# A change to a kernel

A Trainium2 kernel in raw Bass. Each change is traced through the code before it is run; then its result is given, and at the end why.

## The inputs

From the reference program:

~~~python
D_MODEL = 1024
BATCH = 1
SEQ = 512
DEPTH = 2
HEAD_DIM = 64
BLOCK = 128
EPS = 1e-6
NEG = -1e30
A_HEADS = 8
A_KV_HEADS = 2
IDX_HEADS = 8
IDX_DIM = 64
TOPK_MAX = 256
LRU_WIDTH = 512
LRU_BLOCKS = 8
CONV_WIDTH = 4
LRU_C = 8.0
C_HEADS = 8
Q_LORA = 256
KV_LORA = 128
QK_NOPE = 64
QK_ROPE = 32
V_DIM = 64
ROPE_THETA = 10000.0
D_HEADS = 8
D_KV_HEADS = 2
WINDOW = 128
N_BRANCH = 4
BRANCH_WIDTH = 512
N_ALIBI = A_HEADS + D_HEADS
D_FF = 2816
IN_SPLITS = (A_HEADS * HEAD_DIM, A_KV_HEADS * HEAD_DIM, A_KV_HEADS * HEAD_DIM,
             IDX_HEADS * IDX_DIM, IDX_DIM, IDX_HEADS,
             LRU_WIDTH, LRU_WIDTH,
             Q_LORA, KV_LORA + QK_ROPE,
             D_HEADS * HEAD_DIM, D_KV_HEADS * HEAD_DIM, D_KV_HEADS * HEAD_DIM,
             N_BRANCH * D_MODEL)
IN_WIDTH = sum(IN_SPLITS)
kernel_name = "hybrid_gated_dsa_rglru_mla_swa_macaron"
gather_rows = jax.vmap(lambda rows, idx: rows[idx])
~~~

The reference program's inputs, by name, type and shape:

~~~text
x: float32 [1, 512, 1024]
c: float32 [1, 1024]
w_ada: float32 [2, 1024, 9216]
b_ada: float32 [2, 9216]
norm_g: float32 [2, 6, 1024]
ffn1_w_in: float32 [2, 1024, 5632]
ffn1_w_out: float32 [2, 2816, 1024]
w_in: float32 [2, 1024, 7656]
conv_w: float32 [2, 4, 512]
conv_b: float32 [2, 512]
lru_wa: float32 [2, 8, 64, 64]
lru_ba: float32 [2, 512]
lru_wx: float32 [2, 8, 64, 64]
lru_bx: float32 [2, 512]
lru_lambda: float32 [2, 512]
mla_g_q: float32 [2, 256]
mla_g_kv: float32 [2, 128]
mla_w_uq: float32 [2, 256, 768]
mla_w_ukv: float32 [2, 128, 1024]
swa_sinks: float32 [2, 8]
w_branch: float32 [2, 4, 512, 1024]
w_out: float32 [2, 1024, 1024]
ffn2_w_in: float32 [2, 1024, 5632]
ffn2_w_out: float32 [2, 2816, 1024]
~~~

## The kernel

This version passes the check below. Parts that the changes do not touch are left out, as marked.

~~~python
from contextlib import ExitStack
import numpy as np
import concourse.bass as bass
from concourse import mybir
F32 = mybir.dt.float32
F32R = mybir.dt.float32r
ALU = mybir.AluOpType
ACT = mybir.ActivationFunctionType
AX_X = mybir.AxisListType.X
P = 128
DEPTH, D, T, FF = 2, 1024, 512, 2816
KD = D // P
TB = T // P
FT = FF // P
HEADS, HD = 8, 64
# ... lines 16 to 26 left out
RING, LEAD = 4, 3
# ... lines 28 to 37 left out
VTOK_BANK = {"D": 7, "A": 3}
# ... lines 39 to 43 left out
S_SLOTS, PT_SLOTS = 4, 3
# ... lines 45 to 47 left out
        for it in units:
# ... lines 49 to 80 left out
    first = list(quarters([("in", "dq", j) for j in range(4)] + [("in", "aq", j) for j in range(4)] +
                        [("in", "ak", 0), ("in", "av", 0)]))
# ... lines 83 to 108 left out
MIXER = list(mixer_schedule())
BRANCHES = ["C", "D", "A", "B"]
# ... lines 111 to 114 left out
UNIT_KINDS = ("in", "uq", "ukv", "gate", "branch", "out")
MIX_UNITS = [it for it in MIXER if it[0] in UNIT_KINDS]
# ... lines 117 to 124 left out
FFN_UNITS = 2 * FT + FT
U_FFN = (0, FFN_UNITS + len(MIX_UNITS))
U_MIX = FFN_UNITS
UNITS = 2 * FFN_UNITS + len(MIX_UNITS)
U_OF = {it: U_MIX + i for i, it in enumerate(MIX_UNITS)}
# ... lines 130 to 138 left out
def ends(l, n):
    return l == DEPTH - 1 and n == 2
class Signal:
    def __init__(self, sem, per_layer, start=0):
        self.sem, self.per_layer, self.start = sem, per_layer, start
    def at(self, l, n):
        return l * self.per_layer + (self.start + n)
def trunk_kernel(nc, stream, ada, ada0, pars, par0, cvec, ccol, consts, mixc, lruw, x_in, out):
    with ExitStack() as ctx:
        base = 16512
        marks = {}
        def at(name, shape, dt, where):
            return nc.alloc_sbuf_tensor_at(name, shape, dt, offset=base + where)
        K = 1024
        x = at("x", [P, TB, D], F32, 0)
        hH = at("h_high", [P, KD, T], F32R, 16 * K)
        hL = at("h_low", [P, KD, T], F32R, 32 * K)
        xn = at("x_norm", [P, KD, T], F32, 32 * K)
        raw = at("w_raw", [P, RING, 1024], F32, 48 * K)
# ... lines 158 to 163 stand in the diff
        tanh_g = at("tanh_gate", [P, 2, T], F32, Z0)
        act = at("ffn_act", [P, 2, T], F32, Z0 + 4 * K)
        X0 = Z0 + 8 * K
        ada_raw = at("ada_raw", [P, 2, 1024], F32, X0)
        silu_c = at("silu_c", [P, D], F32, X0 + 8 * K)
        ada_start = at("ada_start", [P, 2 * KD, D], F32, M0)
        c_row = at("c_row", [P, D], F32, M0 + 64 * K)
        silu_start = at("silu_start", [P, D], F32, M0 + 68 * K)
        x_start = at("x_start", [P, TB, D], F32, M0 + 72 * K)
# ... lines 173 to 178 left out
        hu_act = at("h_full_act", [P, 2, 2 * P], F32, Z0 + 4 * K)
# ... lines 180 to 182 left out
        hu = at("h_full", [P, 2, 2 * P], F32, X0 + 10 * K)
        yH = [at(f"y_high{i}", [P, 4, T], F32R, M0 + 16 * K * i) for i in range(2)]
        yL = [at(f"y_low{i}", [P, 4, T], F32R, M0 + 16 * K * i + 8 * K) for i in range(2)]
# ... lines 186 to 238 left out
        ident = tiny("ident", P)
# ... lines 240 to 245 left out
        vecA = tiny("vec_scale", KD)
# ... lines 247 to 265 left out
        bank = [ctx.enter_context(nc.psum_tensor(f"bank{i}", [P, T], F32)) for i in range(8)]
# ... lines 267 to 269 left out
        hi_ready = [sig(f"hi_ready{i}", 0) for i in range(RING)]
        lo_ready = [sig(f"lo_ready{i}", 0, 1) for i in range(RING)]
        unit_done = [sig(f"unit_done{i}", 0, 1) for i in range(RING)]
# ... lines 273 to 299 left out
        NB = 3
        CN = 3
# ... lines 302 to 320 left out
        xn_ready = sig("x_norm_ready", TB * NB, TB)
        hua_ready = sig("h_full_act_ready", KD * NB)
        tr_ready = sig("h_t_ready", KD * NB)
        hu_ready = sig("h_full_ready", KD * NB)
        hh_ready = sig("h_high_ready", 2 * KD * NB + CN)
        h_ready = sig("h_ready", 2 * KD * NB + CN)
# ... lines 327 to 373 left out
        sp_exp = sig("softplus_exp", 1)
        sp_in = sig("softplus_in", 1)
        lru_params = sig("lru_params", 1)
# ... lines 377 to 391 stand in the diff
            eng.wait_ge(lo_ready[slot].sem, lo_ready[slot].at(0, n + i + 1))
            return slot
# ... lines 394 to 411 stand in the diff
                eng.wait_ge(y_done.sem, y_done.at(l, (TB - 1) * n + tb + 1))
            else:
                wait_unit(eng, l, u_last)
        block = ctx.enter_context(nc.Block())
        @block.sync
        def _(sp):
# ... lines 418 to 420 left out
            sp.dma_start(ident[:, :], consts[:, 0:P]).then_inc(consts_in.sem, 16)
            for tb in range(TB):
                sp.dma_start(x[:, tb], x_in[:, tb]).then_inc(x_loaded[tb].sem, 16)
            for g in range(KD):
                sp.dma_start(ada_start[:, 2 * g:2 * g + 2], ada0[:, 2 * g:2 * g + 2]).then_inc(ada_start_in[g].sem, 16)
                if g == 0:
                    for u in range(LEAD):
                        sp.dma_start(raw[:, u], stream[u]).then_inc(raw_full[u].sem, 16)
            sp.dma_start(raw[:, LEAD], stream[LEAD]).then_inc(raw_full[LEAD].sem, 16)
            sp.dma_start(ones[:, :], consts[:, P:2 * P]).then_inc(late_in.sem, 16)
            sp.dma_start(all_par[:, :, :], pars).then_inc(late_in.sem, 16)
            def load_unit(l, u, i=0):
# ... lines 433 to 436 left out
                src = stream[bass.ds(l * UNITS + u + RING * i, 1)]
                sp.dma_start(raw[:, slot], src.rearrange("a p n -> p (a n)")).then_inc(raw_full[slot].sem, 16)
            def load_ada(s, src, l, n):
                sp.wait_ge(ada_used.sem, ada_used.at(l, n + s - 1))
                sp.dma_start(ada_raw[:, s % 2], src.rearrange("a b p n -> p (a b n)")).then_inc(
# ... lines 442 to 525 left out
        def _(pool):
# ... lines 527 to 548 left out
            for l in range(DEPTH):
                for f in range(2):
                    def turn(i):
                        for pp in range(2):
                            pool.wait_ge(ffn_hi.sem, ffn_hi.at(l, f * FT + 2 * i + pp + 1))
                            m = bass.ds(2 * i + pp, 1)
                            pool.tensor_tensor(fL[:, m, :], act[:, pp:pp + 1, :], fH[:, m, :].bitcast(F32),
                                               ALU.subtract).then_inc(ffn_lo.sem, 1)
# ... lines 557 to 566 left out
        def bank_of(it):
            return bank[{"ckv": 2, "misc": 3}.get(it[1], U_BANK[it] % 2)]
        def evict(s, l, it, dst, scale=1.0):
            wait_unit(s, l, U_OF[it])
            s.activation(dst, bank_of(it)[:, :], ACT.Copy, scale=scale).then_inc(u_evicted.sem, 1)
        def merged_high(s, l, m0):
            for m in (m0, m0 + 1):
                s.wait_ge(merged_ready.sem, merged_ready.at(l, m + 1))
                s.activation(mH[:, m], merged[:, m], ACT.Copy).then_inc(mhi_ready.sem, 1)
        def merged_low(v, l, m0):
            for m in (m0, m0 + 1):
                v.wait_ge(mhi_ready.sem, mhi_ready.at(l, m + 1))
                op = v.tensor_tensor(mL[:, m], merged[:, m], mH[:, m].bitcast(F32), ALU.subtract)
            op.then_inc(mlo_ready.sem, 1)
        def scalar_mixer(s, l, split_high, squares_0):
# ... lines 582 to 588 stand in the diff
                    if name == "cq":
                        evict(s, l, it, latent[:, j])
                        if j == 1:
                            split_high(s, l, U_OF[it] + LEAD)
                    elif name == "ckv":
                        evict(s, l, it, latent[:, 2])
                    elif name == "misc":
                        for i in range(CN):
# ... lines 597 to 600 left out
                        wait_unit(s, l, U_OF[it])
# ... lines 602 to 628 left out
                elif kind == "gate":
# ... lines 630 to 635 left out
                    if use is not None:
                        s.wait_ge(v_evicted.sem, v_evicted.at(l, use + 1))
                    wait_unit(s, l, U_OF[it])
# ... lines 639 to 642 left out
                elif kind == "cnorm":
                    for j in range(CN):
                        s.wait_ge(u_ready.sem, u_ready.at(l, j + 1))
                        s.activation(yH[0][:, j], tu[:, j % 2], ACT.Copy).then_inc(hh_ready.sem, 1)
# ... lines 647 to 735 left out
                elif kind == "scan":
                    j = it[1]
                    s.wait_ge(yb_ready.sem, yb_ready.at(l, j + 1))
                    s.activation(yH[Y_OF["B"]][:, j], lru_v[:, j], ACT.Copy).then_inc(yhi_ready.sem, 1)
# ... lines 740 to 745 left out
        def _(s):
# ... lines 747 to 760 left out
            def x_norm(l, n, tb):
                s.wait_ge(rsx_ready.sem, rsx_ready.at(l, TB * n + tb + 1))
                s.activation(xn[:, :, tb * P:(tb + 1) * P], x[:, tb].rearrange("p (k n) -> p k n", k=KD), ACT.Copy,
                             scale=rsx[:, tb:tb + 1]).then_inc(xn_ready.sem, 1)
            def closing(l, n, u_last):
                for tb in range(TB):
                    s.drain()
                    wait_y(s, l, n, tb, u_last)
                    s.activation(junk[:, 0], bank[tb][:, :], ACT.Square, accum_out=ssq1[:, tb:tb + 1]
                                 ).then_inc(ssq1_ready.sem, 1)
                    if ends(l, n):
# ... lines 772 to 828 stand in the diff
            s.wait_ge(consts_in.sem, 16 * 4)
            s.activation(skt[:, KD:2 * KD], skt[:, 0:KD], ACT.Tanh, scale=0.5).then_inc(c_tanh.sem, 1)
            s.activation(silu_start[:, :], c_row[:, :], ACT.Tanh, scale=0.5).then_inc(c_tanh.sem, 1)
# ... lines 832 to 838 left out
            for tb in range(2):
                s.activation(x_start[:, tb], x[:, tb], ACT.Copy, scale=rsx[:, tb:tb + 1]).then_inc(start_xn[0].sem, 1)
            split_high(s, 0, 0)
            for j in range(KD):
# ... lines 843 to 846 left out
                s.activation(tu[:, j % 2], bank[4 + j % 4][:, :], ACT.Identity, scale=vecA[:, j:j + 1],
                             bias=mod[:, 7 * KD + j:7 * KD + j + 1]).then_inc(start_hu.sem, 1)
                s.wait_ge(start_hu.sem, j + 1)
                s.activation(hH[:, j], tu[:, j % 2], ACT.Copy).then_inc(start_hh.sem, 1)
# ... lines 851 to 854 left out
            for l in range(DEPTH):
                if l > 0:
                    opening(l, -1, U_FFN[0])
                for f in range(2):
                    u0 = U_FFN[f]
                    def turn(i, first=False):
                        for pp in range(2):
# ... lines 862 to 864 left out
                            wait_unit(s, l, u0 + 2 * pp, i)
                            s.wait_ge(pair_done.sem, pair_done.at(l, m - 1))
                            s.activation(tanh_g[:, pp], bank[2 * pp][:, :], ACT.Tanh, scale=0.5
                                         ).then_inc(gate_tanh.sem, 1)
                            split_high(s, l, u0 + 2 * pp + 1 + LEAD, i)
                            s.wait_ge(pair_done.sem, pair_done.at(l, m + 1))
                            s.activation(fH[:, bass.ds(2 * i + pp, 1), :], act[:, pp:pp + 1, :], ACT.Copy
                                         ).then_inc(ffn_hi.sem, 1)
                    turn(0, True)
                    with s.Fori(1, FT // 2) as i:
                        turn(i)
                    if f == 0:
# ... lines 877 to 883 stand in the diff
                    closing(l, n, u0 + FFN_UNITS - 1)
                    if f == 0:
                        opening(l, 0, U_MIX)
                        scalar_mixer(s, l, split_high, squares_0)
                        closing(l, 1, U_OF[("out", KD - 1)])
                        opening(l, 1, U_FFN[1])
# ... lines 890 to 921 left out
        def vector_mixer(v, l, diagonal, normalise, gain_build, gains_0):
            kept = None
            for it in MIXER:
                kind = it[0]
                if kind in UNIT_KINDS and kept is not None:
                    split_low(v, l, kept)
# ... lines 928 to 934 stand in the diff
                    v.wait_ge(pv_done.sem, pv_done.at(l, STEPS))
                    v.memset(rx[:, :, 0:PAD], 0.0).then_inc(pads_ready.sem, 1)
                elif kind == "cstats":
                    v.wait_ge(sq_used.sem, sq_used.at(l, CN))
                    v.tensor_scalar(ms[:, 0:TB], bank[7][:, 0:TB], 1.0 / 256, EPS, ALU.mult, ALU.add)
                    v.drain()
                    v.tensor_scalar(ms[:, TB:2 * TB], bank[7][:, 8:8 + TB], 1.0 / P, EPS, ALU.mult, ALU.add
# ... lines 942 to 950 left out
                elif kind == "qrope":
# ... lines 952 to 957 left out
                    v.tensor_tensor(qR[:, u], qR[:, u], q_swap[:, :], ALU.add).then_inc(qr_evicted.sem, 1)
                    v.drain()
                elif kind == "krope":
# ... lines 961 to 970 left out
                    v.tensor_tensor(kR[64:96, :], k_swap[64:96, :], kR[64:96, :], ALU.add).then_inc(kr_ready.sem, 1)
# ... lines 972 to 976 left out
                elif kind == "index":
# ... lines 978 to 987 left out
                    else:
                        v.scalar_tensor_tensor(pick[b][:, :], relu_sb[:, n % 2, 0:w], wi[:, c:c + 1], pick[b][:, :],
                                               ALU.mult, ALU.add).then_inc(index_added.sem, 1)
# ... lines 991 to 1119 left out
        def _(v):
# ... lines 1121 to 1125 left out
                def low(j):
                    v.wait_ge(hh_ready.sem, hh_ready.at(l, H_C + j + 1))
                    v.tensor_tensor(yL[0][:, j], tu[:, j % 2], yH[0][:, j].bitcast(F32), ALU.subtract
                                    ).then_inc(h_ready.sem, 1)
# ... lines 1130 to 1138 left out
            def shift_col(which):
                c = SLOT_OF[[3, 6, 0][which]]
                return lambda j: mod[:, c * KD + j:c * KD + j + 1]
# ... lines 1142 to 1152 left out
            def gain_build(l, n):
                v.drain()
                if n != 1:
                    v.wait_ge(ffn_lo.sem, ffn_lo.at(l, (n // 2 + 1) * FT))
# ... lines 1157 to 1179 left out
            def update_x(l, n, tb):
                c = slice(tb, tb + 1)
                v.wait_ge(rsy_ready.sem, rsy_ready.at(l, TB * n + tb + 1))
                for half, y in ((0, yg0[:, tb]), (1, yg1[:, :])):
                    xt = x[:, tb, T * half:T * half + T]
                    v.scalar_tensor_tensor(xt, y, rsy[:, c], xt, ALU.mult, ALU.add).then_inc(x_ready.sem, 1)
            def closing(l, n, u_last):
                for tb in range(TB if ends(l, n) else TB - 1):
                    mean_y(l, n, tb)
                    scaled_y(tb)
                    v.drain()
                    update_x(l, n, tb)
# ... lines 1192 to 1244 stand in the diff
                v.tensor_tensor_reduce(row, row, silu_c[:, :], 1.0, 0.0, ALU.mult, ALU.add,
                                       mod_sum[:, s:s + 1]).then_inc(ada_used.sem, 1)
            for slot in range(RING):
                v.sem_inc(lo_ready[slot].sem, 1)
# ... lines 1249 to 1266 left out
            v.tensor_scalar(msx, sx[:, 0:TB], 1.0 / D, EPS, ALU.mult, ALU.add).then_inc(start_ms.sem, 1)
# ... lines 1268 to 1271 left out
            def start_low(j):
                v.wait_ge(start_hh.sem, j + 1)
                v.tensor_tensor(hL[:, j], tu[:, j % 2], hH[:, j].bitcast(F32), ALU.subtract).then_inc(start_h.sem, 1)
# ... lines 1275 to 1304 left out
            v.sem_inc(hu_ready.sem, KD)
            v.sem_inc(hua_ready.sem, KD)
            v.sem_inc(hh_ready.sem, 2 * KD)
            v.sem_inc(h_ready.sem, 2 * KD)
            v.wait_ge(late_in.sem, 32)
            for l in range(DEPTH):
# ... lines 1311 to 1315 left out
                for f in range(2):
# ... lines 1317 to 1323 left out
                    def turn(i, half=0, c=None, first=False):
                        def steps(group):
                            if c is not None:
                                for s in ADA_ROWS[half][group]:
                                    if s == 0:
                                        v.wait_ge(silu_in.sem, silu_in.at(l, 16 * (f + 1)))
                                    full = ada_full[s % 2]
                                    v.wait_ge(full.sem, full.at(l, 16 * (4 * c + s // 2 + 1)))
                                    ada_step(s)
                        for pp in range(2):
# ... lines 1334 to 1341 left out
                            opens = first and pp == 0
# ... lines 1343 to 1346 left out
                            wait_unit(v, l, u0 + 2 * pp + 1, i)
# ... lines 1348 to 1358 left out
                            turn(2 * i + 1, 1, i + c0)
                            add_bias(i + c0)
                    with v.Fori(2 * ada_chunks(l, f), FT // 2) as i:
                        turn(i)
# ... lines 1363 to 1369 stand in the diff
                        if q == FT // 2:
                            gains_0(l, n)
                        if f == 0 and q < 8:
                            v.wait_ge(ada_full[q % 2].sem, ada_full[q % 2].at(l, 16 * (4 * ADA_OUT + q // 2 + 1)))
# ... lines 1374 to 1376 left out
                    closing(l, n, u0 + FFN_UNITS - 1)
                    if f == 0:
                        opening(l, 0, U_MIX)
                        vector_mixer(v, l, diagonal, normalise, gain_build, gains_0)
                        closing(l, 1, U_OF[("out", KD - 1)])
                        opening(l, 1, U_FFN[1])
                        v.sem_inc(ada_free.sem, 1)
            v.drain()
        def out_stage(pe, l, n, u0, units, lhs_h, lhs_l, k_ready, banks_1):
            half = units // 2
            def step(q, kt, tb):
# ... lines 1388 to 1394 stand in the diff
                    banks_1()
                slot = unit_ready(pe, l, u0 + q)
                for kt in range(2):
                    if q < half:
                        k_ready(2 * q + kt)
                    for tb in range(TB):
                        mm = step(q, kt, tb)
                mm.then_inc(unit_done[slot].sem, 1)
# ... lines 1403 to 1409 stand in the diff
                    if tb == TB - 1:
# ... lines 1411 to 1441 stand in the diff
                products(1, k)
        def first_opening(pe):
            def fill(count, b=0):
                for _ in range(count):
                    pe.matmul(bank[b][:, :], ident[:, :], c_row[:, 0:T], start=True, stop=True)
            def scale_row(j):
# ... lines 1448 to 1450 left out
                for k in range(KD):
                    mm = pe.matmul(bank[3][:, j:j + 1], ada_start[:, 2 * j + 1, k * P:(k + 1) * P], recip[:, k:k + 1],
                                   start=k == 0, stop=k == KD - 1)
                mm.then_inc(start_scale.sem, 1)
            def x_tile(j):
                if j >= 4:
                    pe.wait_ge(start_hu.sem, j - 3)
                for tb in range(TB):
                    mm = pe.transpose(bank[4 + j % 4][:, tb * P:(tb + 1) * P], x_start[:, tb, j * P:(j + 1) * P],
                                      ident[:, :])
                mm.then_inc(start_tr.sem, 1)
# ... lines 1462 to 1470 left out
            for k in range(KD):
                if k + 1 < PE_ROWS:
                    scale_row(k + 1)
                if 4 <= k + 3 < KD:
                    x_tile(k + 3)
                pe.wait_ge(start_h.sem, k + 1)
# ... lines 1477 to 1483 stand in the diff
                    fill(1, 3)
        def tensor_mixer(pe, l):
            opening(pe, l, 0, [U_OF[it] for it in MIXER[:LEAD]])
            for it in MIXER[LEAD:]:
# ... lines 1488 to 1492 left out
                first, last = steps[0] == 0, steps[-1] == KD - 1
                kind = it[0]
                if kind in ("in", "gate"):
                    slot = use_of(l, U_OF[it])[0]
                    c = U_BANK[it]
                    if first:
                        unit_ready(pe, l, U_OF[it])
# ... lines 1500 to 1506 stand in the diff
                elif kind == "cstats":
                    for j in range(CN):
                        col = 8 if j == 2 else 0
                        pe.wait_ge(sq_ready.sem, sq_ready.at(l, j + 1))
                        for tb in range(TB):
                            mm = pe.matmul(bank[7][:, col + tb:col + tb + 1], latent_sq[j][:, tb * P:(tb + 1) * P],
                                           ones[:, 0:1], start=j == 0 and tb == 0, stop=True, skip_group_check=True)
                        mm.then_inc(sq_used.sem, 1)
                elif kind == "cbcast":
                    pe.wait_ge(diag2_ready.sem, diag2_ready.at(l, 1))
                    for i in range(2):
                        mm = pe.matmul(bank[5 + i][:, :], ones[:, :], diag2[:, i].rearrange("p t n -> p (t n)"),
                                       start=True, stop=True)
                    mm.then_inc(bc_ready.sem, 1)
                elif kind == "uq":
                    slot = unit_ready(pe, l, U_OF[it])
                    if it[1] == 0:
                        pe.wait_ge(h_ready.sem, h_ready.at(l, H_C + CN))
                    for i in range(3):
# ... lines 1526 to 1532 stand in the diff
                    slot = unit_ready(pe, l, U_OF[it])
                    for t in range(8):
                        if t < 2:
                            pe.wait_ge(qn_evicted.sem, qn_evicted.at(l, 2 + t + 1))
                        elif t < 4:
                            pe.wait_ge(q_raw_ready.sem, q_raw_ready.at(l, t - 1))
                        else:
# ... lines 1540 to 1546 stand in the diff
                            vh, vl = wH[:, slot, T:2 * T], wL[:, slot, T:2 * T]
                            pe.matmul(o[:, :], yH[0][:, 2, tb], vh, start=True, stop=False)
                            pe.matmul(o[:, :], yL[0][:, 2, tb], vh, start=False, stop=False)
                            mm = pe.matmul(o[:, :], yH[0][:, 2, tb], vl, start=False, stop=True)
                        mm.then_inc(kv_done.sem if t < 7 else unit_done[slot].sem, 1)
                elif kind == "wi":
                    pe.wait_ge(u_evicted.sem, u_evicted.at(l, U_BANK[("in", "misc", 0)] + 1))
                    for tb in range(TB):
                        mm = pe.transpose(bank[3][:, tb * P:(tb + 1) * P], misc[:, tb * P:(tb + 1) * P], ident[:, :])
                    mm.then_inc(wi_psum.sem, 1)
                elif kind == "index":
# ... lines 1558 to 1567 left out
                    for i in range(2 if n % 2 == 0 else 0):
                        rows = slice(64 * i, 64 * i + 64)
                        pe.matmul(bank[4 + (n + i) % 4][:, 0:P * (b + 1)], iq[rows, h // 2, b * P:(b + 1) * P],
                                  (misc, ik)[i][rows, 0:P * (b + 1)], start=True, stop=True).then_inc(dots_ready.sem, 1)
                elif kind == "vtok":
                    br = it[1]
                    src = {"A": av, "D": dv}[br]
# ... lines 1575 to 1578 left out
                    for tb in range(TB):
                        mm = pe.transpose(bank[VTOK_BANK[br]][:, tb * P:(tb + 1) * P], src[:, tb * P:(tb + 1) * P], ident[:, :])
                    mm.then_inc(vt_psum.sem, 1)
# ... lines 1582 to 1585 left out
                elif kind == "branch":
# ... lines 1587 to 1591 left out
                    if mp == 0 and first:
# ... lines 1593 to 1597 left out
                            pe.wait_ge(vt_ready.sem, vt_ready.at(l, 2))
                    for step in steps:
                        m, k = step // 4, step % 4
# ... lines 1601 to 1607 stand in the diff
                elif kind == "lru":
                    j = it[1]
                    pe.wait_ge(conv_ready.sem, conv_ready.at(l, j + 1))
# ... lines 1611 to 1628 left out
        def tensor_attention(pe, l, st):
            if st < NS:
# ... lines 1631 to 1642 left out
                if br == "C" and g % 4 == 0:
                    if g > 0:
                        pe.wait_ge(shifted.sem, shifted.at(l, g))
                    for i in range(4):
                        rows = slice(64 * (i % 2), 64 * (i % 2) + 64)
                        pe.matmul(score_bank(g + i)[:, 0:P * nk], qN[rows, (h + i) // 2, q], kN[rows, (h + i) // 2, kk],
                                  start=True, stop=False)
                    for i in range(4):
                        rows = slice(32 * i, 32 * i + 32)
                        pe.matmul(score_bank(g + i)[:, 0:P * nk], qR[rows, h // 4, q], kR[rows, kk], start=False,
                                  stop=True).then_inc(scores_ready.sem, 1)
                elif br != "C" and g % 2 == 0:
                    pe.wait_ge(shifted.sem, shifted.at(l, g))
                    qq, kx = (aq, ak) if br == "A" else (dq, dk)
                    for i in range(2):
                        rows = slice(64 * i, 64 * i + 64)
                        pe.matmul(bank[4 + (g + i) % 2][:, 0:P * nk], qq[rows, h, q], kx[rows, kk], start=True,
                                  stop=True).then_inc(scores_ready.sem, 1)
            if TR_LAG <= st < NS + TR_LAG:
# ... lines 1662 to 1666 left out
                for i in range(nk):
                    mm = pe.transpose(bank[6][:, i * P:(i + 1) * P], s_sb[:, g % S_SLOTS, i * P:(i + 1) * P],
                                      ident[:, :])
                mm.then_inc(pt_ready.sem, 1)
        def tensor_values(pe, l, st):
            g = st - PV_LAG
            pair = g % HEADS // 2
# ... lines 1674 to 1678 left out
            for i in range(keys(g)[4]):
                for e in range(2):
# ... lines 1681 to 1683 left out
                    mm = pe.matmul(bank[7][HD * e:HD * e + HD, pair * P:(pair + 1) * P], vv,
                                   pt_sb[(g - 1 + e) % PT_SLOTS][:, i * P:(i + 1) * P], start=i == 0,
                                   stop=i == nk - 1)
            mm.then_inc(pv_done.sem, 1)
        @block.tensor
        def _(pe):
            for slot in range(RING):
                pe.sem_inc(unit_done[slot].sem, 1)
# ... lines 1692 to 1694 left out
            for l in range(DEPTH):
                for f in range(2):
                    u0 = U_FFN[f]
                    def turn(i, units=range(4)):
                        for j in units:
                            if j % 2 == 0:
# ... lines 1701 to 1708 stand in the diff
                        opening(pe, l, 1 if f else -1, [u0 + j for j in range(LEAD)])
                    turn(0, range(LEAD, 4))
                    with pe.Fori(1, FT // 2) as i:
                        turn(i)
                    def k_ready(k):
                        pe.wait_ge(ffn_lo.sem, ffn_lo.at(l, f * FT + k + 1))
                    def banks_1():
                        pe.wait_ge(pair_done.sem, pair_done.at(l, f * FT + FT))
                    out_stage(pe, l, 2 * f, u0 + 2 * FT, FT, fH, fL, k_ready, banks_1)
# ... lines 1718 to 1725 left out
def _mixer_units(w_in, w_uq, w_ukv, w_branch, w_out):
    splits = {}
    at = 0
# ... lines 1729 to 1735 left out
    def cols(name, j):
# ... lines 1737 to 1747 left out
    for it in MIX_UNITS:
# ... lines 1749 to 1835 left out
~~~

## The check

Each version is built for the chip and then run in the instruction-level simulator with its race detector on. The run must end, and the outputs must be finite and agree with the reference within bounds. A version can fail by a data race, a semaphore race, a deadlock, NaN or inf, wrong values, a read of memory that it has not written, or a refusal by the build. The simulator fills memory that was never written with NaN and refuses most reads of bytes that still belong to an earlier tile.

## Change 1, to the kernel above

~~~diff
--- before.py
+++ after.py
@@ -158,6 +158,11 @@
         wH = at("w_high", [P, RING, 1024], F32R, 64 * K)
         wL = at("w_low", [P, RING, 1024], F32R, 80 * K)
         M0 = 96 * K
+        lead = {"mixer": [0, 8, 16], "ffn2": [40, 48, 32], "ffn1": [0, 8, 16]}
+        leadH = {n: [at(f"lead_high_{n}{i}", [P, 1024], F32R, M0 + w * K) for i, w in enumerate(ws)]
+                 for n, ws in lead.items()}
+        leadL = {n: [at(f"lead_low_{n}{i}", [P, 1024], F32R, M0 + w * K + 4 * K) for i, w in enumerate(ws)]
+                 for n, ws in lead.items()}
         fH = at("ffn_high", [P, FT, T], F32R, M0)
         fL = at("ffn_low", [P, FT, T], F32R, M0 + FT * 2 * K)
         Z0 = M0 + 88 * K
@@ -377,15 +382,29 @@
         stored = sig("stored", 0)
         def use_of(l, u):
             return (l * UNITS + u) % RING, (l * UNITS + u) // RING
+        def lead_of(l, u):
+            l, u = (l + 1, u - UNITS) if u >= UNITS else (l, u)
+            for name, u0 in (("ffn1", U_FFN[0]), ("mixer", U_MIX), ("ffn2", U_FFN[1])):
+                if u0 <= u < u0 + LEAD and (l > 0 or name != "ffn1"):
+                    return name, u - u0
+            return None
+        def weights(l, u):
+            at_lead = lead_of(l, u)
+            if at_lead:
+                return leadH[at_lead[0]][at_lead[1]], leadL[at_lead[0]][at_lead[1]]
+            slot = use_of(l, u)[0]
+            return wH[:, slot], wL[:, slot]
         def split_high(eng, l, u, i=0):
             slot, n = use_of(l, u)
             eng.wait_ge(raw_full[slot].sem, raw_full[slot].at(0, 16 * (n + i + 1)))
-            eng.wait_ge(unit_done[slot].sem, unit_done[slot].at(0, n + i))
-            eng.activation(wH[:, slot], raw[:, slot], ACT.Copy).then_inc(hi_ready[slot].sem, 1)
+            if lead_of(l, u) is None:
+                eng.wait_ge(unit_done[slot].sem, unit_done[slot].at(0, n + i))
+            eng.activation(weights(l, u)[0][:, :], raw[:, slot], ACT.Copy).then_inc(hi_ready[slot].sem, 1)
         def split_low(eng, l, u, i=0):
             slot, n = use_of(l, u)
             eng.wait_ge(hi_ready[slot].sem, hi_ready[slot].at(0, n + i + 1))
-            eng.tensor_tensor(wL[:, slot], raw[:, slot], wH[:, slot].bitcast(F32), ALU.subtract
+            high, low = weights(l, u)
+            eng.tensor_tensor(low[:, :], raw[:, slot], high[:, :].bitcast(F32), ALU.subtract
                               ).then_inc(lo_ready[slot].sem, 1)
         def unit_ready(eng, l, u, i=0):
             slot, n = use_of(l, u)
@@ -394,18 +413,18 @@
         def wait_unit(eng, l, u, i=0):
             slot, n = use_of(l, u)
             eng.wait_ge(unit_done[slot].sem, unit_done[slot].at(0, n + i + 1))
-        def product(eng, o, slot, col, rows, rhs_h, rhs_l, first, last):
-            a, b = wH[rows, slot, col:col + P], wL[rows, slot, col:col + P]
+        def product(eng, o, w, col, rows, rhs_h, rhs_l, first, last):
+            a, b = w[0][rows, col:col + P], w[1][rows, col:col + P]
             eng.matmul(o, a, rhs_h, start=first, stop=False)
             eng.matmul(o, a, rhs_l, start=False, stop=False)
             return eng.matmul(o, b, rhs_h, start=False, stop=last)
-        def token_product(eng, o, slot, kt, lhs_h, lhs_l, first, last):
-            a, b = wH[:, slot, kt * T:(kt + 1) * T], wL[:, slot, kt * T:(kt + 1) * T]
+        def token_product(eng, o, w, kt, lhs_h, lhs_l, first, last):
+            a, b = w[0][:, kt * T:(kt + 1) * T], w[1][:, kt * T:(kt + 1) * T]
             eng.matmul(o, lhs_h, a, start=first, stop=False)
             eng.matmul(o, lhs_l, a, start=False, stop=False)
             return eng.matmul(o, lhs_h, b, start=False, stop=last)
         def h_at(n):
-            return 2 * KD * (n + 1) + (CN if n == 1 else 0)
+            return 2 * KD * (n + 1) + (CN if n >= 1 else 0)
         H_C = 2 * KD * 2
         def wait_y(eng, l, n, tb, u_last):
             if tb < TB - 1:
@@ -582,7 +601,7 @@
             for it in MIXER:
                 kind = it[0]
                 opens = it in MIXER[:LEAD + 1]
-                if kind in UNIT_KINDS and not opens and (kind != "out" or it[1] < KD - LEAD):
+                if kind in UNIT_KINDS and not opens:
                     split_high(s, l, U_OF[it] + LEAD)
                 if kind == "in":
                     name, j = it[1], it[2]
@@ -772,57 +791,55 @@
                         continue
                     if tb >= 1:
                         x_norm(l, n, tb - 1)
-                    if tb == 2:
-                        split_high(s, l, u_last + 1)
                     if tb < TB - 1:
                         x_squares(l, n, tb)
-                    if tb == 2:
-                        split_high(s, l, u_last + 2)
-                        split_high(s, l, u_last + 3)
+                    if tb == TB - 2:
+                        first_tiles(l, n)
+            def full(l, n, pair, j):
+                shift = shift_col(n % NB)
+                s.wait_ge(tr_ready.sem, tr_ready.at(l, KD * (n + 1) + 4 * pair + j // 2 + 1))
+                if j >= 6:
+                    s.wait_ge(h_ready.sem, h_ready.at(l, h_at(n) + KD * pair + j - 3))
+                s.activation(hu_act[:, j % 2], bank[4 + j // 2][:, 2 * P * (j % 2):2 * P * (j % 2 + 1)],
+                             ACT.Identity, scale=vecA[:, j:j + 1], bias=shift(j)).then_inc(hua_ready.sem, 1)
+            def high(l, n, pair, j):
+                done = KD // 2 * (2 * (n + 1) + pair) + 2 * (j // 4) + j % 2 + 1
+                if j % 4 < 2:
+                    s.wait_ge(hu_ready.sem, hu_ready.at(l, done))
+                    src = hu[:, j % 2]
+                else:
+                    s.wait_ge(hua_ready.sem, hua_ready.at(l, done))
+                    src = hu_act[:, j % 2]
+                s.activation(hH[:, j, 2 * P * pair:2 * P * (pair + 1)], src, ACT.Copy).then_inc(hh_ready.sem, 1)
+            def first_tiles(l, n):
+                full(l, n, 0, 2)
+                high(l, n, 0, 0)
+                high(l, n, 0, 1)
+                high(l, n, 0, 2)
+                full(l, n, 0, 3)
+                high(l, n, 0, 3)
             def opening(l, n, u_first):
-                shift = shift_col(n % NB)
-                def full(pair, j):
-                    s.wait_ge(tr_ready.sem, tr_ready.at(l, KD * (n + 1) + 4 * pair + j // 2 + 1))
-                    if j >= 6:
-                        s.wait_ge(h_ready.sem, h_ready.at(l, h_at(n) + KD * pair + j - 3))
-                    s.activation(hu_act[:, j % 2], bank[4 + j // 2][:, 2 * P * (j % 2):2 * P * (j % 2 + 1)],
-                                 ACT.Identity, scale=vecA[:, j:j + 1], bias=shift(j)).then_inc(hua_ready.sem, 1)
-                def high(pair, j):
-                    done = KD // 2 * (2 * (n + 1) + pair) + 2 * (j // 4) + j % 2 + 1
-                    if j % 4 < 2:
-                        s.wait_ge(hu_ready.sem, hu_ready.at(l, done))
-                        src = hu[:, j % 2]
-                    else:
-                        s.wait_ge(hua_ready.sem, hua_ready.at(l, done))
-                        src = hu_act[:, j % 2]
-                    s.activation(hH[:, j, 2 * P * pair:2 * P * (pair + 1)], src, ACT.Copy).then_inc(hh_ready.sem, 1)
-                high(0, 0)
-                high(0, 1)
-                full(0, 2)
-                high(0, 2)
-                full(0, 3)
-                high(0, 3)
+                high(l, n, 0, 4)
                 x_squares(l, n, TB - 1)
-                full(0, 6)
-                high(0, 4)
-                high(0, 5)
+                full(l, n, 0, 6)
+                high(l, n, 0, 5)
+                high(l, n, 0, 6)
                 x_norm(l, n, TB - 1)
-                high(0, 6)
-                full(0, 7)
-                high(0, 7)
+                full(l, n, 0, 7)
+                high(l, n, 0, 7)
                 split_high(s, l, u_first + LEAD)
-                full(1, 2)
-                high(1, 0)
-                high(1, 1)
-                full(1, 3)
-                high(1, 2)
-                high(1, 3)
-                full(1, 6)
-                high(1, 4)
-                high(1, 5)
-                full(1, 7)
-                high(1, 6)
-                high(1, 7)
+                full(l, n, 1, 2)
+                high(l, n, 1, 0)
+                high(l, n, 1, 1)
+                full(l, n, 1, 3)
+                high(l, n, 1, 2)
+                high(l, n, 1, 3)
+                full(l, n, 1, 6)
+                high(l, n, 1, 4)
+                high(l, n, 1, 5)
+                full(l, n, 1, 7)
+                high(l, n, 1, 6)
+                high(l, n, 1, 7)
             def shift_col(which):
                 c = SLOT_OF[[3, 6, 0][which]]
                 return lambda j: mod[:, c * KD + j:c * KD + j + 1]
@@ -877,7 +894,7 @@
                         s.wait_ge(sp_in.sem, sp_in.at(l, 1))
                         s.activation(lt[1][:, :], lt[0][:, :], ACT.Exp, scale=-1.0).then_inc(sp_exp.sem, 1)
                     n = 2 * f
-                    for q in range(FT - LEAD):
+                    for q in range(FT - LEAD if ends(l, n) else FT):
                         split_high(s, l, u0 + 2 * FT + q + LEAD)
                         if q == FT // 2:
                             squares_0(l, n, u0 + 2 * FT + FT // 2 - 1)
@@ -928,7 +945,7 @@
                     kept = None
                 if it in PARTED:
                     kept = U_OF[it] + LEAD
-                elif kind in UNIT_KINDS and it != MIXER[0] and (kind != "out" or it[1] < KD - LEAD):
+                elif kind in UNIT_KINDS and it != MIXER[0]:
                     split_low(v, l, U_OF[it] + LEAD)
                 v.drain()
                 if kind == "in" and it[1] == "rx" and it[2] == 0:
@@ -1192,53 +1209,50 @@
                     if ends(l, n):
                         v.drain()
                         continue
-                    if tb == 2:
-                        split_low(v, l, u_last + 1)
+                    if tb == TB - 2:
+                        full(l, n, 0, 0)
+                        full(l, n, 0, 1)
                     mean_x(l, n, tb)
-                    if tb == 2:
-                        split_low(v, l, u_last + 2)
-                        split_low(v, l, u_last + 3)
+                    if tb == TB - 2:
+                        for j in range(3):
+                            low(l, n, 0, j)
                 v.drain()
+            def low(l, n, pair, j):
+                cols = slice(2 * P * pair, 2 * P * (pair + 1))
+                v.wait_ge(hh_ready.sem, hh_ready.at(l, h_at(n) + KD * pair + j + 1))
+                v.tensor_tensor(hL[:, j, cols], (hu if j % 4 < 2 else hu_act)[:, j % 2],
+                                hH[:, j, cols].bitcast(F32), ALU.subtract).then_inc(h_ready.sem, 1)
+            def full(l, n, pair, j):
+                shift = shift_col(n % NB)
+                if j % 2 == 0:
+                    v.wait_ge(tr_ready.sem, tr_ready.at(l, KD * (n + 1) + 4 * pair + j // 2 + 1))
+                v.tensor_scalar(hu[:, j % 2], bank[4 + j // 2][:, 2 * P * (j % 2):2 * P * (j % 2 + 1)],
+                                vecA[:, j:j + 1], shift(j), ALU.mult, ALU.add).then_inc(hu_ready.sem, 1)
             def opening(l, n, u_first):
-                shift = shift_col(n % NB)
-                def low(pair, j):
-                    cols = slice(2 * P * pair, 2 * P * (pair + 1))
-                    v.wait_ge(hh_ready.sem, hh_ready.at(l, h_at(n) + KD * pair + j + 1))
-                    v.tensor_tensor(hL[:, j, cols], (hu if j % 4 < 2 else hu_act)[:, j % 2],
-                                    hH[:, j, cols].bitcast(F32), ALU.subtract).then_inc(h_ready.sem, 1)
-                def full(pair, j):
-                    if j % 2 == 0:
-                        v.wait_ge(tr_ready.sem, tr_ready.at(l, KD * (n + 1) + 4 * pair + j // 2 + 1))
-                    v.tensor_scalar(hu[:, j % 2], bank[4 + j // 2][:, 2 * P * (j % 2):2 * P * (j % 2 + 1)],
-                                    vecA[:, j:j + 1], shift(j), ALU.mult, ALU.add).then_inc(hu_ready.sem, 1)
+                low(l, n, 0, 3)
                 mean_y(l, n, TB - 1)
-                full(0, 0)
-                full(0, 1)
                 scaled_y(TB - 1)
-                low(0, 0)
-                low(0, 1)
+                full(l, n, 0, 4)
                 v.drain()
                 update_x(l, n, TB - 1)
+                low(l, n, 0, 4)
+                full(l, n, 0, 5)
                 v.drain()
-                full(0, 4)
-                low(0, 2)
-                full(0, 5)
-                low(0, 3)
                 mean_x(l, n, TB - 1)
-                for j in range(4, KD):
-                    low(0, j)
+                for j in range(5, KD):
+                    low(l, n, 0, j)
                 split_low(v, l, u_first + LEAD)
                 v.drain()
-                full(1, 0)
-                full(1, 1)
-                low(1, 0)
-                low(1, 1)
+                full(l, n, 1, 0)
+                full(l, n, 1, 1)
+                low(l, n, 1, 0)
+                low(l, n, 1, 1)
                 v.drain()
-                full(1, 4)
-                low(1, 2)
-                full(1, 5)
+                full(l, n, 1, 4)
+                low(l, n, 1, 2)
+                full(l, n, 1, 5)
                 for j in range(3, KD):
-                    low(1, j)
+                    low(l, n, 1, j)
                 v.drain()
             def ada_step(s):
                 row = ada_raw[:, s % 2]
@@ -1363,7 +1377,7 @@
                     if f == 0:
                         lru_parameters(v, l)
                     n = 2 * f
-                    for q in range(FT - LEAD):
+                    for q in range(FT - LEAD if ends(l, n) else FT):
                         split_low(v, l, u0 + 2 * FT + q + LEAD)
                         if q == 1:
                             gain_build(l, n)
@@ -1388,7 +1402,7 @@
                 a, j = q // half, q % half
                 k = 2 * j + kt
                 cols = slice(tb * P, (tb + 1) * P)
-                return token_product(pe, bank[4 - 4 * a + tb][:, :], use_of(l, u0 + q)[0], kt, lhs_h[:, k, cols],
+                return token_product(pe, bank[4 - 4 * a + tb][:, :], weights(l, u0 + q), kt, lhs_h[:, k, cols],
                                      lhs_l[:, k, cols], k == 0, k == units - 1)
             for q in range(units - RING):
                 if q == half:
@@ -1403,7 +1417,11 @@
             if units == 2 * RING:
                 banks_1()
             for tb in range(TB):
+                if tb == TB - 1 and not ends(l, n):
+                    h_block(pe, l, n, 0)
                 for q in range(units - RING, units):
+                    if tb == TB - 1 and q == units - RING // 2 and not ends(l, n):
+                        h_block(pe, l, n, 1)
                     slot = unit_ready(pe, l, u0 + q)
                     for kt in range(2):
                         mm = step(q, kt, tb)
@@ -1411,31 +1429,29 @@
                         mm.then_inc(unit_done[slot].sem, 1)
                 if tb < TB - 1:
                     mm.then_inc(y_done.sem, 1)
+        def h_block(pe, l, n, tb):
+            pe.wait_ge(xn_ready.sem, xn_ready.at(l, TB * n + tb + 1))
+            for j in range(KD):
+                at = 2 * P * (j % 2) + P * (tb % 2)
+                mm = pe.transpose(bank[4 + j // 2][:, at:at + P], xn[:, j, tb * P:(tb + 1) * P], ident[:, :])
+                if tb % 2 and j % 2:
+                    mm.then_inc(tr_ready.sem, 1)
         def opening(pe, l, n, units):
-            def h_block(tb):
-                pe.wait_ge(xn_ready.sem, xn_ready.at(l, TB * n + tb + 1))
-                for j in range(KD):
-                    at = 2 * P * (j % 2) + P * (tb % 2)
-                    mm = pe.transpose(bank[4 + j // 2][:, at:at + P], xn[:, j, tb * P:(tb + 1) * P], ident[:, :])
-                    if tb % 2 and j % 2:
-                        mm.then_inc(tr_ready.sem, 1)
             def products(pair, k):
                 cols = slice(2 * P * pair, 2 * P * (pair + 1))
                 pe.wait_ge(h_ready.sem, h_ready.at(l, h_at(n) + KD * pair + k + 1))
                 for j, slot in enumerate(slots):
-                    mm = product(pe, bank[j][:, cols], slot, k * P, slice(0, P), hH[:, k, cols], hL[:, k, cols], k == 0,
-                                 k == KD - 1)
+                    mm = product(pe, bank[j][:, cols], weights(l, units[j]), k * P, slice(0, P), hH[:, k, cols],
+                                 hL[:, k, cols], k == 0, k == KD - 1)
                     if pair == 1 and k == KD - 1:
                         mm.then_inc(unit_done[slot].sem, 1)
-            h_block(0)
-            h_block(1)
             slots = [unit_ready(pe, l, u) for u in units]
             pe.wait_ge(xn_ready.sem, xn_ready.at(l, TB * n + 3))
             for k in range(KD - 2):
                 products(0, k)
             pe.wait_ge(h_ready.sem, h_ready.at(l, h_at(n) + KD))
-            h_block(2)
-            h_block(3)
+            h_block(pe, l, n, 2)
+            h_block(pe, l, n, 3)
             for k in range(KD - 2, KD):
                 products(0, k)
             for k in range(KD):
@@ -1477,7 +1493,7 @@
                 if k == 0:
                     slots = [unit_ready(pe, 0, u) for u in range(LEAD)]
                 for j, slot in enumerate(slots):
-                    mm = product(pe, bank[j][:, :], slot, k * P, slice(0, P), hH[:, k], hL[:, k], k == 0, k == KD - 1)
+                    mm = product(pe, bank[j][:, :], weights(0, j), k * P, slice(0, P), hH[:, k], hL[:, k], k == 0, k == KD - 1)
                     if k == KD - 1:
                         mm.then_inc(unit_done[slot].sem, 1)
                 if PE_ROWS - 1 <= k < KD - 2:
@@ -1500,7 +1516,7 @@
                         if it[1] != "misc":
                             pe.wait_ge(u_evicted.sem, u_evicted.at(l, c - 1))
                     for k in steps:
-                        mm = product(pe, bank_of(it)[:, :], slot, k * P, slice(0, P), hH[:, k], hL[:, k], k == 0,
+                        mm = product(pe, bank_of(it)[:, :], weights(l, U_OF[it]), k * P, slice(0, P), hH[:, k], hL[:, k], k == 0,
                                      k == KD - 1)
                     if last:
                         mm.then_inc(unit_done[slot].sem, 1)
@@ -1526,7 +1542,7 @@
                         if it[1] == 1 and i < 2:
                             pe.wait_ge(qn_evicted.sem, qn_evicted.at(l, i + 1))
                         for k in range(2):
-                            mm = product(pe, bank[4 + i if i < 2 else 6 + it[1]][:, :], slot, (2 * i + k) * P, slice(0, P), yH[0][:, k],
+                            mm = product(pe, bank[4 + i if i < 2 else 6 + it[1]][:, :], weights(l, U_OF[it]), (2 * i + k) * P, slice(0, P), yH[0][:, k],
                                          yL[0][:, k], k == 0, k == 1)
                         mm.then_inc(uq_done.sem if i < 2 else unit_done[slot].sem, 1)
                 elif kind == "ukv":
@@ -1540,7 +1556,7 @@
                             pe.wait_ge(kv_evicted.sem, kv_evicted.at(l, t - 3))
                         o = bank[4 + t % 4]
                         if t < HEADS // 2:
-                            mm = product(pe, o[:, :], slot, P * t, slice(0, P), yH[0][:, 2], yL[0][:, 2],
+                            mm = product(pe, o[:, :], weights(l, U_OF[it]), P * t, slice(0, P), yH[0][:, 2], yL[0][:, 2],
                                          True, True)
                         else:
                             tb = slice((t - HEADS // 2) * P, (t - HEADS // 2 + 1) * P)
@@ -1601,7 +1617,7 @@
                         use = V_BANK[("proj", n, 2 * mp + m)]
                         if k == 0:
                             pe.wait_ge(v_evicted.sem, v_evicted.at(l, use - 1))
-                        mm = product(pe, bank[2 + use % 2][:, :], slot, step * P, slice(0, P), yH[i][:, k], yL[i][:, k],
+                        mm = product(pe, bank[2 + use % 2][:, :], weights(l, U_OF[it]), step * P, slice(0, P), yH[i][:, k], yL[i][:, k],
                                      k == 0, k == 3)
                     if last:
                         mm.then_inc(unit_done[slot].sem, 1)
@@ -1701,8 +1717,8 @@
                                 pe.wait_ge(pair_done.sem, pair_done.at(l, f * FT + 2 * i + j // 2 - 1))
                             slot = unit_ready(pe, l, u0 + j, i)
                             for k in range(KD):
-                                mm = product(pe, bank[j][:, :], slot, k * P, slice(0, P), hH[:, k], hL[:, k], k == 0,
-                                             k == KD - 1)
+                                mm = product(pe, bank[j][:, :], weights(l, u0 + j + RING), k * P, slice(0, P), hH[:, k], hL[:, k],
+                                             k == 0, k == KD - 1)
                             mm.then_inc(unit_done[slot].sem, 1)
                     pe.wait_ge(pair_done.sem, pair_done.at(l, f * FT))
                     if f or l:
~~~

### Trace

1. Hunks in order.
 - `leadH`/`leadL`: nine 4 KiB pairs inside M0, at +0/8/16 K (mixer, ffn1) and +40/48/32 K (ffn2).
 - `lead_of`, `weights`, `split_high`, `split_low`: lead units use those bytes, and `split_high` drops its `unit_done` wait for them.
 - `product`, `token_product`: take a weight pair. `h_at`: `CN` for n >= 1.
 - Scalar and vector mixer: the three last `out` items now split the ffn2 leads.
 - Scalar and vector closing/opening: `full`, `high`, `low` hoisted; tiles 0 to 3 of pair 0 begin at tb == 2.
 - Out loops run to `FT` unless `ends`.
 - `out_stage`: `h_block` 0 and 1 before and inside tb == 3 (banks 4 to 7, `xn_ready`, `tr_ready`).
 - Remaining PE calls: `weights(...)` for `slot`.

2. Does a lead write for the mixer land on fH while PE reads it? fH tile k sits at M0 + 2K·k, so M0..24K is tiles 0..11. With FT = 22 and half = 11, q = 11..17 reads k = 0..13; the tail q = 18..21 reads k = 14..21. The split at q = 18 is unit 21, not a lead, and waits for `unit_done` of unit 17. Leads follow at q = 19, 20, 21 on the same scalar queue. MATMULs finish in program order, so tiles 0..13 are past use. fL starts at M0+44K and is not touched. The vector half follows through `hi_ready`. The same count holds for ffn1 leads of layer 1, written in layer 0's second out stage.

3. ffn2 leads, M0+32..56K: the split at `out` 4 is unit `out` 7 and waits for `out` 3, by which time PE has run all branch work and k = 0..7 once. The tail still reads `mH`, `mL`. Their offsets are among the left out lines; the printed yH/yL end at M0+32K. Nothing printed overlaps.

4. Are leads overwritten before use? ffn2 lead 0 (40..48K) covers fH 20, 21 and fL 0, 1; fL[0] needs `ffn_hi`, which follows `pair_done`, after units 0 and 1. Lead 1 (48..56K) is fL 2..5, needed only after pair 2. Lead 2 is fH 16..19, far later. ffn1 lead 0 is fH 0..3, written after unit 1 is done; lead 1 is fH 4..7 and lead 2 fH 8..11, later turns. Mixer leads lie on yH[0], yL[0], yH[1]; `cnorm` writes yH[0] after `ckv` and `cq` were evicted. `latent` and the first eviction targets have left out offsets.

5. Names in loops: `turn` on PE uses `weights(l, u0 + j + RING)`, that is u0+4..u0+7: never a lead, same slot modulo 4. The printed turn split starts at u0+4, likewise no lead. Layer 0 units 0..2 give `None` because of `l > 0 or name != "ffn1"`, so `first_opening` reads wH. `u >= UNITS` maps to layer 1 unit 0, the same pair PE asks for. `ukv` still uses `wH[:, slot]`, and `ukv` is not among the first three units, which the opening multiplies by hH.

6. Counters for n = 2 against the next layer's n = -1. `h_ready`: `h_at(2)` = 48 + 3 = 51, and `at(1, h_at(-1))` = 2·8·3 + 3 = 51. `tr_ready`: 24 both ways. `hu_ready`: 4·6 = 24 and 24. `xn_ready`: 4 + 9 = 13 and 12 + 4 - 3 = 13. `shift_col(2 % 3)` equals `shift_col(-1 % 3)`. The `h_at` edit is therefore what the earlier calls need.

7. Can PE stall in tb == 3? `h_block(0)` wants x_norm of tb 0, which scalar does in its tb 1 pass after `y_done` of tb 1, already posted. `h_block(1)` wants x_norm(1), done in the tb 2 pass after `y_done` of tb 2, posted before tb 3 starts. The old split at tb 2 waited for units finishing in tb 3; its removal takes that wait away. Scalar then runs `first_tiles`: `full(…, 2)` needs `tr_ready` +2, posted by `h_block(1)`; PE goes on to q = units-2. `high` 0 and 1 need `hu_ready` from vector's `full` 0, 1, placed after `update_x(2)`, which needs nothing after `first_tiles`. x_squares(2) precedes `first_tiles`, so `mean_x(2)` can finish, then `low` 0..2. No cycle.

8. Opening order, vector: low 3 (hh 4, in `first_tiles`), mean_y(3) (scalar Square at tb 3), scaled_y, full 4, drain, update_x, low 4. Scalar: x_norm(2), high 4 (hu 3, from full 4), x_squares(3), full 6 (h_ready +3, low 2 done), high 5 (full 5), high 6, x_norm(3) after mean_x(3), full 7 (low 3), high 7. Vector's low 5 and 6 meet hh 6 and 7; low 7 comes after x_norm(3). Scalar's hh order remains 0..7, so counts name the right tiles. hu[0] is refilled by full 4 after low 0 saw high 0; hu[1] likewise by full 5.

9. PSUM: tail units have q >= half, so they use banks 0..3. Banks 4..7 hold the first half, read by `squares_0` and `gains_0` in the out stage; xn_ready comes after both engines have passed them. The Trainium skill's PSUM page makes two engines on one bank and quadrant a collision: bank 4 is read by `full` 0, 1 only after its `tr_ready`, and PE returns to banks 4..7 in `h_block(2)` after `h_ready` +8. Banks 0..2 are rewritten behind the kept `xn_ready` +3 wait.

10. hL and xn share 32K..48K. low(0, j) writes columns 0..255 of tile j, exactly xn for tb 0 and 1; the chain hh, `hu_ready`/`hua_ready`, `tr_ready` closes it. x_norm(2), (3) write other columns. hH in tb 2 is written while PE runs out units, which read fH/fL or mH/mL; the last hH reader precedes them.

11. Does scalar's `full(…, 2)` read vecA and mod too early, now ahead of any `hu_ready` wait? `gain_build` ran at q == 1 in the FFN stage; scalar's `rsx_ready` waits for tb 0 and 1 depend on vector's later closing work, past `v.drain()`. hu_act at Z0+4K shares `act`, whose pool readers finished before `ffn_lo` let the out stage proceed.

12. New bodies keep their drains: scaled_y then drain before update_x. New names are unique; `full` inside `steps` is local. Operands are ordinary SBUF or PSUM reads by vector and scalar.

13. Weighing: no fault follows from printed lines. The riskiest access is the lead write without its `unit_done` wait; the preceding non-lead split on the same queue (unit 17, or `out` 3) closes it. Hidden offsets of `mH`, `mL` and `latent` leave some risk of a data race. The forecast is that the version will pass.

Verdict before the run: it passes the check (chance of passing: 77 in 100).

### Result

The version passed the check. It also gave the right result on a Trainium2 chip.

## Why change 1 passed

A near version failed with a data race:

~~~text
RaceCondition: Single-core race (core 0)
READ(h_high_50) without proper synchronization with prior op WRITE(h_high_50) which is Activation instruction #888, but this READ is only synchronized with Activation instructions through #886.
Prior Instruction I-3985 : ACT Activation wait:S[h_full_ready]>=25 out=[dt.float32r@h_high_50_set:[[4096, 128], [1, 256]]] in=[dt.float32@h_full_92_set:[[512, 128], [1, 256]], 0, 1, 0] func=ActivationFunctionType.Copy  update:S[h_high_ready]++1
[cut]
~~~

From that version to this one:

~~~diff
--- before.py
+++ after.py
@@ -425,5 +425,5 @@
             return eng.matmul(o, lhs_h, b, start=False, stop=last)
         def h_at(n):
-            return 2 * KD * (n + 1) + (CN if n == 1 else 0)
+            return 2 * KD * (n + 1) + (CN if n >= 1 else 0)
         H_C = 2 * KD * 2
         def wait_y(eng, l, n, tb, u_last):
~~~

The place most easily broken is the join between layers. `closing(l, 2, …)` now starts tiles of the following layer's opening with n = 2, which the opening itself finishes with n = -1, l + 1. `h_at` is therefore called with n = 2. Before that point `h_high_ready` stands at 16 + 16 + 3 + 16 = 51, and `at(1, h_at(-1))` is also 51. `CN if n >= 1` gives `h_at(2)` = 48 + 3 = 51, so `low(l, n, 0, 0)` waits for 52, the increment of the matching `high`.

The near version has `CN if n == 1`, hence 48 and a wait for 49, already met. The message names the unordered write: a Copy into 256 columns of `h_high` that waits for `h_full_ready` >= 25. In layer 0, `high(l, 2, 0, 0)` computes `done` = 4·6 + 1 = 25. The reader is cut off; it is likely vector's `low` for tile 0, which reads `hH[:, j, cols]`. PE's products use n = -1 in layer 1 and so wait correctly. The old code called the opening with n = -1, 0 and 1 only, so `n == 1` sufficed there. The deciding rule is a count in the code: a wait that is to cover its producer must name a count that is not already met before that producer has finished.

The trace in hindsight. The forecast was right. Step 6 decided it: it recounts `h_at(2)` as 51 against 51 for the next layer's n = -1, and says the `h_at` edit is "what the earlier calls need". The near version's run confirms that. Steps 3, 4, 9 and 11 rest partly on left-out lines: the offsets of `mH`, `mL` and `latent`, the bodies of `squares_0` and `gains_0`, and where `vecA` is written. The pass settles those doubts for the simulator, and the chip run gave the right result. Step 13 ranked the lead write without `unit_done` as riskiest; the near version broke at the counter instead, which step 6 had already closed.

To carry over. When work moves across a layer boundary and is called with a new phase index, recompute every semaphore target for that index and compare it with the same point counted from the next layer, including one-off increments such as `CN`.
